# A change to a kernel

A Trainium2 kernel in raw Bass. Each change is traced through the code before it is run; then its result is given, and at the end why.

## The inputs

From the reference program:

~~~python
D_MODEL = 1024
BATCH = 1
SEQ = 1024
DEPTH = 1
HEAD_DIM = 64
ATTN_HEADS = 8
ATTN_KV_HEADS = 2
ATTN_GROUP = ATTN_HEADS // ATTN_KV_HEADS
WINDOW = 128
ATTN_WIDTH = ATTN_HEADS * HEAD_DIM
ATTN_KV_WIDTH = ATTN_KV_HEADS * HEAD_DIM
RET_HEADS = 4
RET_HEAD_DIM = 128
RET_WIDTH = RET_HEADS * RET_HEAD_DIM
RET_CHUNK = 128
PEER_HEADS = 8
PEER_N_KEYS = 128
PEER_N_EXPERTS = PEER_N_KEYS * PEER_N_KEYS
PEER_QUERY_DIM = 256
PEER_HALF_DIM = PEER_QUERY_DIM // 2
PEER_TOPK = 16
PEER_BLOCK = 128
DEEPNORM_ALPHA = (2 * DEPTH) ** 0.25
DEEPNORM_BETA = (8 * DEPTH) ** -0.25
LN_EPS = 1e-5
GN_EPS = 1e-5
IN_SPLITS = (ATTN_WIDTH, ATTN_KV_WIDTH, ATTN_KV_WIDTH, RET_WIDTH, RET_WIDTH, RET_WIDTH, RET_WIDTH, D_MODEL, D_MODEL)
IN_WIDTH = sum(IN_SPLITS)
V_COLUMN_GROUPS = (2, 5)
kernel_name = "hybrid_swa_retention_peer_deepnorm"
_drawn_inputs = setup_inputs
def setup_inputs(seed: int = 0) -> dict:
    key = jax.random.key(seed)
    ks = jax.random.split(key, 16)
    f32 = jnp.float32
    def normal(k, shape, scale):
        return jax.random.normal(k, shape, f32) * scale
    col_scale = np.concatenate([np.full((w,), DEEPNORM_BETA if i in V_COLUMN_GROUPS else 1.0, np.float32)
                                for i, w in enumerate(IN_SPLITS)])
    return {
        "x": normal(ks[0], (BATCH, SEQ, D_MODEL), 1.0),
        "w_in": normal(ks[1], (DEPTH, D_MODEL, IN_WIDTH), D_MODEL ** -0.5) * jnp.asarray(col_scale),
        "attn_sinks": normal(ks[2], (DEPTH, ATTN_HEADS), 0.5),
        "ret_gn_gain": 1.0 + normal(ks[3], (DEPTH, RET_WIDTH), 0.02),
        "w_attn_branch": normal(ks[4], (DEPTH, ATTN_WIDTH, D_MODEL), DEEPNORM_BETA * ATTN_WIDTH ** -0.5),
        "w_ret_branch": normal(ks[5], (DEPTH, RET_WIDTH, D_MODEL), DEEPNORM_BETA * RET_WIDTH ** -0.5),
        "w_out": normal(ks[6], (DEPTH, D_MODEL, D_MODEL), DEEPNORM_BETA * D_MODEL ** -0.5),
        "ln_mix_gain": 1.0 + normal(ks[7], (DEPTH, D_MODEL), 0.02),
        "ln_mix_bias": normal(ks[8], (DEPTH, D_MODEL), 0.02),
        "w_peer_query": normal(ks[9], (DEPTH, D_MODEL, PEER_HEADS * PEER_QUERY_DIM), D_MODEL ** -0.5),
        "peer_sub_keys": normal(ks[10], (DEPTH, 2, PEER_N_KEYS, PEER_HALF_DIM), PEER_HALF_DIM ** -0.5),
        "peer_down": normal(ks[11], (DEPTH, PEER_N_EXPERTS, D_MODEL), D_MODEL ** -0.5),
        "peer_up": normal(ks[12], (DEPTH, PEER_N_EXPERTS, D_MODEL), DEEPNORM_BETA),
        "ln_ffn_gain": 1.0 + normal(ks[13], (DEPTH, D_MODEL), 0.02),
        "ln_ffn_bias": normal(ks[14], (DEPTH, D_MODEL), 0.02),
    }
def setup_inputs(seed=0):
    import zlib
    import numpy as np
    out = dict(_drawn_inputs(seed))
    spreads = {}
    factors = {'attn_sinks': 4.683, 'ret_gn_gain': 5.16, 'ln_ffn_gain': 2.741, 'ln_ffn_bias': 2.873}
    for name, (base, spread) in spreads.items():
        noise = np.random.default_rng([zlib.crc32(name.encode()), seed]).standard_normal(out[name].shape)
        drawn = base * np.exp(spread * noise) if base else spread * noise
        out[name] = __import__('jax').numpy.asarray(drawn.astype(out[name].dtype))
    for name, factor in factors.items():
        out[name] = (out[name] * factor).astype(out[name].dtype)
    return out
~~~

## The kernel

This version passes the check below. Parts that the changes do not touch are left out, as marked.

~~~python
from contextlib import ExitStack
import concourse.bass as bass
import numpy as np
from concourse import mybir
F32 = mybir.dt.float32
U32 = mybir.dt.uint32
ALU = mybir.AluOpType
ACT = mybir.ActivationFunctionType
AX = mybir.AxisListType.X
P = 128
D = 1024
KD = D // P
S = 1024
TILES = 2
NT = TILES * P
BLOCKS = S // NT
HD, KVH, GROUP = 64, 2, 4
AH = KVH * GROUP
RH = 4
PH, TOPK, NK = 8, 16, 128
SLOTS = PH * TOPK
ALPHA = float(2.0 ** 0.25)
EPS = 1e-5
FAR = 1.0e30
LOWEST = -3.0e38
RING = 10
PAIR = 2
GROUPS = TILES * SLOTS // PAIR
TGROUPS = SLOTS // PAIR
_ROUNDS = -(-GROUPS // (RING // PAIR))
_SHORT = _ROUNDS * (RING // PAIR) - GROUPS
PLACE = [j for r in range(_ROUNDS) for j in range(RING // PAIR - ((r + 1) * _SHORT // _ROUNDS > r * _SHORT // _ROUNDS))]
WRING = 3
BANKS = 6
PICKS = ["rows", "columns", "softmax"]
PARTS = (
    [("kv",), ("qa", 0), ("qa", 1), ("scores", 0, 0), ("qr", 0), ("turn", 0, 0), ("scores", 0, 1),
     ("qr", 1), ("pv", 0, 0), ("turn", 0, 1), ("scores", 1, 0), ("kr", 0), ("pv", 0, 1), ("turn", 1, 0),
     ("scores", 1, 1), ("kr", 1), ("pv", 1, 0), ("turn", 1, 1), ("vr", 0), ("pv", 1, 1), ("vr", 1),
     ("gr", 0), ("ret_scores", 0), ("gr", 1), ("ret_out", 0), ("gate", 0), ("ret_turn", 0),
     ("ret_scores", 1), ("gate", 1), ("ret_out", 1), ("ret_turn", 1)]
    + [p for m in range(0, KD, 2)
       for p in ([("gate", m), ("gate", m + 1)] if m else []) + [("branch", m), ("branch", m + 1)]]
    + [("out", n) for n in range(4)] + [("norm", 0), ("x1turn", 0), ("norm", 1), ("x1turn", 1)]
    + [p for h in range(PH) for p in (("query", h), ("halves", h))]
    + [("pick", 0, s) for s in PICKS] + [("publish",)]
)
TAIL = tuple([("rank", h) for h in range(PH)] + [("pick", 1, s) for s in PICKS])
TAIL_EVERY = 2
TAIL_GROUPS = TAIL_EVERY * len(TAIL)
_LONG = ("halves", "kv", "qa", "qr", "kr", "vr", "gr", "gate", "out", "query", "scores", "ret_out", "norm")
EFFORT = np.cumsum([4 if p[0] in _LONG or p[0] == "pick" else 2 for p in PARTS]).tolist()
PAIRS = [p for p in PARTS if p[0] in ("kv", "qa", "qr", "kr", "vr", "gr", "gate", "out", "query")
         or (p[0] == "branch" and p[1] % 2 == 0)]
PAIR_AT = {p: n for n, p in enumerate(PAIRS)}
for _m in range(1, KD, 2):
    PAIR_AT[("branch", _m)] = PAIR_AT[("branch", _m - 1)]
USES = []
# ... lines 59 to 61 left out
USE_AT = {u: n for n, u in enumerate(USES)}
LAST_USE = [USE_AT[(p[0], p[1] + 1, 0) if p[0] == "branch" else (*p, 0)] for p in PAIRS]
BANK_USES = [len(range(b, len(USES), BANKS)) for b in range(BANKS)]
BUF_PAIRS = [len(range(b, len(PAIRS), WRING)) for b in range(WRING)]
C_IDENT, C_DIST, C_RMASK, C_QDEC, C_KDEC, C_IOTA, C_END = np.cumsum([0, P, 2 * P, RH * P, RH * P, RH, TOPK]).tolist()
R_MG, R_MB, R_FG, R_FB, R_GN, R_SINK, R_END = np.cumsum([0, D, D, D, D, RH * P, AH]).tolist()
def log_gammas():
    return np.log1p(-(2.0 ** (-5.0 - np.arange(RH, dtype=np.float32)))).astype(np.float32)
# ... lines 70 to 75 left out
    pos = np.arange(P, dtype=np.float32)
# ... lines 77 to 83 left out
def build(nc, xT_d, xn_d, w_d, keys_d, const_d, par_d, rows_d, out_d):
    slopes = [float(2.0 ** (-8.0 * (h + 1) / AH)) for h in range(AH)]
    chunk_decay = [float(np.exp(np.float32(P) * g)) for g in log_gammas()]
    with ExitStack() as ctx:
        def sb(name, shape, dt=F32):
            return ctx.enter_context(nc.sbuf_tensor(name, shape, dt))
        def sem(name):
            return ctx.enter_context(nc.semaphore(name))
        ps = ctx.enter_context(nc.psum_tensor("ps", [P, 8, 512], F32))
# ... lines 93 to 99 left out
        iota = const[:, C_IOTA:C_END]
# ... lines 101 to 103 left out
        rows = sb("rows", [P, RING, 2, D])
# ... lines 105 to 127 left out
        onehot = gates[:, :, :, :].rearrange("p a b n -> p (a b n)").rearrange("p (s a) -> p s a", a=TOPK)
# ... lines 129 to 138 left out
        idxf, posf = (qd[:, 2 * i:2 * i + 2, :] for i in range(2))
        part_e = ret[:, 0:2 * SLOTS].rearrange("p (a s) -> p a s", a=2)
        posu = ret[:, 2 * SLOTS:].bitcast(U32).rearrange("p (a s) -> p a s", a=2)
        topv = sb("topv", [P, PH, TOPK])
        topp = sb("topp", [P, SLOTS], U32)
# ... lines 144 to 149 left out
        hdot = sb("hdot", [P, 2, PAIR])
        hact = sb("hact", [P, 2, PAIR])
        diag = sb("diag", [P, 2, PAIR, P])
# ... lines 153 to 167 left out
        mix_step, fin_step = sem("mix_step"), sem("fin_step")
        published = sem("published")
        gathered = [sem(f"gathered{b}") for b in range(RING)]
        dots_done, gelu_done, diag_ready = sem("dots_done"), sem("gelu_done"), sem("diag_ready")
        up_done, acc_read = sem("up_done"), sem("acc_read")
# ... lines 173 to 175 left out
        def at(b, per, n):
            return b * per + n
        def started(b):
            return not isinstance(b, int) or b > 0
        def filled(b, *use):
            return at(b, len(USES), USE_AT[use] + 1)
        def bank_no(*use):
            return USE_AT[use] % BANKS
        def bank_of(*use):
            return ps[:, bank_no(*use), :]
        def free(b, *use):
            return at(b, BANK_USES[bank_no(*use)], USE_AT[use] // BANKS + 1)
        def stands(b, *uses):
            last = {bank_no(*u): u for u in sorted(uses, key=USE_AT.get)}
            return [(emptied[n], free(b, *u) + 1) for n, u in last.items()]
        def buffer(g, i):
            return PLACE[g] * PAIR + i
        def arrived(b, g):
            return at(b, 16 * PLACE.count(PLACE[g]), 16 * PLACE[:g + 1].count(PLACE[g]))
        def used_before(b, g):
            n = max([m for m in range(g) if PLACE[m] == PLACE[g]], default=None)
            if n is None:
                return at(b, GROUPS, max(m for m in range(GROUPS) if PLACE[m] == PLACE[g]) + 1 - GROUPS) if started(b) else None
            return at(b, GROUPS, n + 1)
        def settle(eng):
            eng.sem_inc(passed[eng is pool_engine], 1)
        def spread(g, mix, done):
            if g < TAIL_GROUPS:
                return
            share = EFFORT[-1] * (g - TAIL_GROUPS + 1) / (GROUPS - TAIL_GROUPS - 4)
            goal = sum(effort <= share for effort in EFFORT)
            while done[0] < goal:
                next(mix)
                done[0] += 1
        block = ctx.enter_context(nc.Block())
        @block.sync
        def _(sp):
            def loads(b):
                if started(b):
                    sp.wait_ge(bank_full, at(b, len(USES), 0))
                sp.dma_start(xT[:, :, :], xT_d[bass.ds(b, 1)].rearrange("b p k n -> (b p) k n")).then_inc(xT_landed, 16)
                for n, pair in enumerate(PAIRS):
                    if n >= WRING:
                        sp.wait_ge(bank_full, at(b, len(USES), LAST_USE[n - WRING] + 1))
                    elif started(b):
                        last = max(m for m in range(len(PAIRS)) if m % WRING == n)
                        sp.wait_ge(bank_full, at(b - 1, len(USES), LAST_USE[last] + 1))
                    sp.dma_start(weights[:, n % WRING].rearrange("p u k c -> p (u k c)"),
                                 w_d[n]).then_inc(landed[n % WRING], 16)
                    if isinstance(b, int) and n == 0:
                        sp.dma_start(const[:, :], const_d).then_inc(const_landed, 16)
                    if isinstance(b, int) and n == WRING - 1:
                        sp.dma_start(par[:, :], par_d).then_inc(par_landed, 16)
                        sp.dma_start(keys[:, :, :], keys_d).then_inc(keys_landed, 16)
                    if pair == ("gate", 5):
                        sp.wait_ge(bank_full, filled(b, "ret_turn", 1, 0))
                        sp.dma_start(x1n[:, :, :],
                                     xn_d[bass.ds(b, 1)].rearrange("b p t d -> (b p) t d")).then_inc(xn_landed, 16)
            loads(0)
            with sp.Fori(1, BLOCKS) as b:
                loads(b)
        @block.gpsimd
        def _(pool):
            def gathers(b):
                for g in range(GROUPS):
                    t, s0 = g // TGROUPS, (g % TGROUPS) * PAIR
                    if g % TGROUPS == 0:
                        pool.wait_ge(published, at(b, TILES, t + 1))
                    if used_before(b, g) is not None:
                        pool.wait_ge(up_done, used_before(b, g))
                        settle(pool)
                    for i in range(PAIR):
                        buf = buffer(g, i)
                        pool.indirect_dma_start(
                            out=rows[:, buf].rearrange("p a d -> p (a d)"), out_offset=None, in_=rows_d,
                            in_offset=bass.IndirectOffsetOnAxis(ap=expert[:, t, s0 + i:s0 + i + 1], axis=0),
                        ).then_inc(gathered[buf], 16)
            gathers(0)
            with pool.Fori(1, BLOCKS) as b:
                gathers(b)
        @block.scalar
        def _(act):
            def copy(out, use, b, scale=1.0, part=None):
                act.wait_ge(bank_full, filled(b, *use))
                bank = bank_of(*use)
                act.activation(out, bank if part is None else bank[part], ACT.Copy, scale=scale).then_inc(emptied[bank_no(*use)], 1)
            def mixer(b, parts=PARTS):
                for part in parts:
                    kind, *pos = part
                    if kind == "qa":
                        i = pos[0]
                        if i == 0 and started(b):
                            act.wait_ge(published, at(b, TILES, 0))
                        copy(qT[:, 2 * i:2 * i + 2, :].rearrange("p j n -> p (j n)"), (*part, 0), b, HD ** -0.5)
                    elif kind in ("qr", "kr"):
# ... lines 271 to 274 left out
                    elif kind == "scores":
                        c, h = pos
                        n = c * KVH + h
                        lo = P if isinstance(b, int) and b == 0 and c == 0 else 0
                        act.wait_ge(max_ready, at(b, 2 * KVH, n + 1))
                        for j in range(GROUP):
                            act.activation(probs[:, j, lo:], probs[:, j, lo:], ACT.Exp, bias=small[:, 4 + j:5 + j],
                                           accum_out=small[:, 12 + j:13 + j])
                        act.activation(small[:, 16:20], small[:, 8:12], ACT.Exp).then_inc(exp_done, 1)
                    elif kind == "turn":
                        c, h = pos
                        for k in range(2):
                            copy(probsT[:, k, :], (*part, k), b)
                    elif kind == "pv":
                        c, h = pos
                        half = slice(HD * h, HD * h + HD)
                        act.wait_ge(bank_full, filled(b, *part, 0))
                        bank = bank_of(*part, 0)
                        act.activation(attnT[half, :, c * P:c * P + P],
                                             bank[half].rearrange("p (j n) -> p j n", j=GROUP), ACT.Copy).then_inc(emptied[bank_no(*part, 0)], 1)
                    elif kind in ("gr", "gate"):
                        n = pos[0]
                        act.wait_ge(bank_full, filled(b, *part, 0))
                        bank = bank_of(*part, 0)
                        if kind == "gate":
                            for bank_emptied, turn in stands(b, ("branch", n - 2, 0) if n >= 2 else ("gr", n, 0)):
                                act.wait_ge(bank_emptied, turn)
                        elif started(b):
                            for bank_emptied, turn in stands(b - 1, ("branch", KD - 2 + n, 0)):
                                act.wait_ge(bank_emptied, turn)
                        ins = act.activation(gates[:, n % 2].rearrange("p a n -> p (a n)"), bank, ACT.Exp, scale=-1.0)
                        if kind == "gate":
# ... lines 307 to 309 left out
                    elif kind == "ret_turn":
                        c = pos[0]
                        act.wait_ge(bank_full, filled(b, *part, 0))
                        bank = bank_of(*part, 0)
                        act.activation(retT[:, :, c * P:c * P + P],
                                             bank.rearrange("p (h n) -> p h n", h=RH), ACT.Copy).then_inc(emptied[bank_no(*part, 0)], 1)
                    elif kind == "x1turn":
                        t = pos[0]
                        for i in range(2):
                            act.wait_ge(bank_full, filled(b, *part, i))
                            bank = bank_of(*part, i)
                            act.activation(xT[:, 4 * i:4 * i + 4, t * P:t * P + P],
                                                 bank.rearrange("p (k n) -> p k n", k=4), ACT.Copy).then_inc(emptied[bank_no(*part, i)], 1)
                    elif kind == "halves":
                        h = pos[0]
                        act.wait_ge(bank_full, filled(b, *part, 0))
                        bank = bank_of(*part, 0)
                        act.activation(kept[:, h].rearrange("p a n -> p (a n)"), bank[:, 2 * NK:], ACT.Copy).then_inc(scores_kept, 1)
                    elif kind == "query":
                        copy(queryT[:, :, :].rearrange("p a n -> p (a n)"), (*part, 0), b)
                    elif kind == "pick" and pos[1] == "softmax":
                        t = pos[0]
                        act.wait_ge(gdiff_ready, at(b, TILES, t + 1))
                        act.activation(topv[:, :, :], topv[:, :, :], ACT.Exp).then_inc(gexp_done, 1)
                    yield
            def peer(b, mix):
                done = [0]
                tail = mixer(b, TAIL)
                for g in range(GROUPS):
                    act.wait_ge(dots_done, at(b, GROUPS, g + 1))
                    if g > 1:
                        act.wait_ge(diag_ready, at(b, GROUPS, g - 1))
                    act.activation(hact[:, g % 2, :], hdot[:, g % 2, :], ACT.Gelu).then_inc(gelu_done, 1)
                    if g < TAIL_GROUPS and g % TAIL_EVERY == 0:
                        next(tail)
                    if mix:
                        spread(g, mix, done)
                    if g == TGROUPS + 12:
                        store(b, 0)
                store(b, 1)
            def store(b, t):
                act.wait_ge(out_ready, at(b, TILES, t + 1))
                act.dma_start(out_d[bass.ds(b, 1), t].rearrange("b p d -> (b p) d"), y[:, :]).then_inc(stored, 16)
            act.sem_inc(stored, 16)
            for _ in mixer(0):
                pass
            with act.Fori(0, BLOCKS - 1) as b:
                peer(b, mixer(b + 1))
            peer(BLOCKS - 1, None)
            act.wait_ge(stored, 16 * (TILES * BLOCKS + 1))
        @block.tensor
        def _(pe):
            def mixer(b, parts=PARTS):
                for part in parts:
                    kind, *pos = part
# ... lines 365 to 518 left out
                                                 queryT[:, half, t * P:t * P + P], keys[:, half, :],
                                                 start=True, stop=True)
                        last.then_inc(bank_full, 1)
                    yield
            def up(b, g):
                t, s0 = g // TGROUPS, (g % TGROUPS) * PAIR
                if g == TGROUPS:
                    pe.wait_ge(acc_read, at(b, TILES, 1))
                pe.wait_ge(diag_ready, at(b, GROUPS, g + 1))
                for i in range(PAIR):
                    buf = buffer(g, i)
                    for n in range(2):
                        last = pe.matmul(acc[:, n * 512:n * 512 + 512], diag[:, g % 2, i, :],
                                         rows[:, buf, 1, n * 512:n * 512 + 512],
                                         start=s0 + i == 0, stop=s0 + i == SLOTS - 1, skip_group_check=True)
                last.then_inc(up_done, 1)
            def peer(b, mix):
                done = [0]
                for g in range(GROUPS):
                    if mix:
                        spread(g, mix, done)
                    if g:
                        up(b, g - 1)
                up(b, GROUPS - 1)
            for _ in mixer(0):
                pass
            with pe.Fori(0, BLOCKS - 1) as b:
                peer(b, mixer(b + 1))
            peer(BLOCKS - 1, None)
        @block.vector
        def _(dve):
            def mixer(b, parts=PARTS):
                chain = 0 if parts is PARTS else MIX_STEPS
                def count():
                    nonlocal chain
                    chain += 1
                    return at(b, MIX_STEPS + TAIL_STEPS, chain)
                def top16(vals, ids, src, scratch):
                    dve.max(vals[:, 0:8], src).then_inc(mix_step, 1)
                    dve.wait_ge(mix_step, count())
                    settle(dve)
                    dve.max_index(ids[:, 0:8], vals[:, 0:8], src)
                    dve.match_replace(scratch, vals[:, 0:8], src, LOWEST).then_inc(mix_step, 1)
                    dve.wait_ge(mix_step, count())
                    settle(dve)
                    dve.max(vals[:, 8:16], scratch).then_inc(mix_step, 1)
                    dve.wait_ge(mix_step, count())
                    settle(dve)
                    return dve.max_index(ids[:, 8:16], vals[:, 8:16], scratch)
                def combine(t, h):
                    sums = cand[:, h % 2, :]
                    dve.tensor_tensor(sums.rearrange("p (i j) -> p i j", i=TOPK),
                                      val[:, t, 0, h].unsqueeze(2).to_broadcast([P, TOPK, TOPK]),
                                      val[:, t, 1, h].unsqueeze(1).to_broadcast([P, TOPK, TOPK]), ALU.add).then_inc(mix_step, 1)
                    dve.wait_ge(mix_step, count())
                    settle(dve)
                    top16(topv[:, h, :], topp[:, h * TOPK:(h + 1) * TOPK], sums, rest[:, 0, :]).then_inc(mix_step, 1)
                    dve.wait_ge(mix_step, count())
                    settle(dve)
                for part in parts:
# ... lines 579 to 588 left out
                    elif kind == "scores":
# ... lines 590 to 602 left out
                        for bank_emptied, turn in stands(b, (*part, 0), (*part, 1)):
                            dve.wait_ge(bank_emptied, turn)
                        dve.tensor_reduce(small[:, 0:4], probs[:, :, lo:], AX, ALU.max).then_inc(mix_step, 1)
                        dve.wait_ge(mix_step, count())
                        sinks = par[:, R_SINK + h * GROUP:R_SINK + (h + 1) * GROUP]
                        dve.tensor_tensor(small[:, 0:4], small[:, 0:4], sinks, ALU.max).then_inc(mix_step, 1)
                        dve.wait_ge(mix_step, count())
                        dve.tensor_scalar(small[:, 4:8], small[:, 0:4], -1.0, None, ALU.mult)
                        dve.tensor_tensor(small[:, 8:12], sinks, small[:, 0:4], ALU.subtract).then_inc(max_ready, 1)
                        dve.wait_ge(exp_done, at(b, 2 * KVH, c * KVH + h + 1))
                        dve.tensor_tensor(small[:, 20:24], small[:, 12:16], small[:, 16:20], ALU.add).then_inc(mix_step, 1)
                        dve.wait_ge(mix_step, count())
                        dve.reciprocal(small[:, 24:28], small[:, 20:24]).then_inc(mix_step, 1)
# ... lines 616 to 626 left out
                    elif kind == "gr":
# ... lines 628 to 631 left out
                        dve.wait_ge(swish_exp, at(b, 2, i + 1))
                        dve.tensor_scalar(e, e, 1.0, None, ALU.add).then_inc(mix_step, 1)
                        dve.wait_ge(mix_step, count())
                        dve.reciprocal(e, e).then_inc(mix_step, 1)
# ... lines 636 to 652 left out
                    elif kind == "ret_scores":
# ... lines 654 to 662 left out
                        for bank_emptied, turn in stands(b, ("qr", 0, 0), ("qr", 1, 0)):
                            dve.wait_ge(bank_emptied, turn)
                        dve.tensor_tensor(qd[:, :, :], qrT[:, :, c * P:c * P + P], qdec, ALU.mult).then_inc(qd_ready, 1)
                    elif kind == "ret_out":
                        c = pos[0]
# ... lines 668 to 685 left out
                        for bank_emptied, turn in stands(b, (*part, 0), ("gr", 0, 0), ("gr", 1, 0)):
                            dve.wait_ge(bank_emptied, turn)
                        dve.tensor_tensor(ret[:, :], ret[:, :], swish[:, c, :], ALU.mult).then_inc(ret_ready, 1)
                        dve.wait_ge(bank_full, filled(b, *part, 1))
                        bank = bank_of(*part, 1)
# ... lines 691 to 695 left out
                    elif kind == "branch":
# ... lines 697 to 699 left out
                        g = gates[:, m % 2].rearrange("p a n -> p (a n)")
                        dve.tensor_tensor(g, g, bank, ALU.mult).then_inc(mix_step, 1)
                        dve.wait_ge(mix_step, count())
                        ins = dve.tensor_tensor(merged[:, m, :], g[:, 0:NT], g[:, NT:], ALU.add)
                        ins.then_inc(emptied[bank_no(*part, 0)], 1)
                    elif kind == "out":
# ... lines 706 to 711 left out
                        dve.scalar_tensor_tensor(out=to, in0=to, scalar=ALPHA,
                                                       in1=bank.rearrange("p (t n) -> p t n", t=TILES),
                                                       op0=ALU.mult, op1=ALU.add).then_inc(emptied[bank_no(*part, 0)], 1)
                    elif kind == "norm":
                        t = pos[0]
# ... lines 717 to 726 left out
                        dve.tensor_scalar(x1n[:, t, :], x1n[:, t, :], mv[:, 0, 0:1], rstd[:, 0:1],
                                               ALU.subtract, ALU.mult).then_inc(mix_step, 1)
                        dve.wait_ge(mix_step, count())
                        dve.tensor_tensor(x1n[:, t, :], x1n[:, t, :], par[:, R_MG:R_MB], ALU.mult).then_inc(mix_step, 1)
                        dve.wait_ge(mix_step, count())
                        dve.tensor_tensor(x1n[:, t, :], x1n[:, t, :], par[:, R_MB:R_FG], ALU.add).then_inc(x1_ready, 1)
                    elif kind == "halves":
                        h = pos[0]
                        dve.wait_ge(scores_kept, at(b, PH, h + 1))
                        bank = bank_of(*part, 0)
                        settle(dve)
# ... lines 738 to 743 left out
                        h = pos[0]
                        for half in range(2):
                            top16(val[:, 1, half, h, :], idx[:, 1, half, h, :], kept[:, h, half, :],
                                  rest[:, half, 0:NK])
                        combine(1, h)
                    elif kind == "pick":
                        t, s = pos
                        if s == "rows":
                            dve.tensor_copy(idxf[:, :, :], idx[:, t].rearrange("p a h k -> p a (h k)")).then_inc(mix_step, 1)
                            dve.wait_ge(mix_step, count())
                        if s in ("rows", "columns"):
                            a = int(s == "columns")
                            dve.tensor_scalar(posu[:, a, :], topp[:, :], *((4, None, ALU.logical_shift_right)
                                                   if a == 0 else (TOPK - 1, None, ALU.bitwise_and))).then_inc(mix_step, 1)
                            dve.wait_ge(mix_step, count())
                            dve.tensor_copy(posf[:, a, :], posu[:, a, :]).then_inc(mix_step, 1)
                            dve.wait_ge(mix_step, count())
                            for part_no in range(2):
                                slots = slice(part_no * SLOTS // 2, (part_no + 1) * SLOTS // 2)
                                dve.tensor_tensor(onehot, posf[:, a, slots].unsqueeze(2).to_broadcast([P, SLOTS // 2, TOPK]),
                                                  iota.unsqueeze(1).to_broadcast([P, SLOTS // 2, TOPK]), ALU.is_equal).then_inc(mix_step, 1)
                                dve.wait_ge(mix_step, count())
                                hot = onehot.rearrange("p (h s) a -> p h s a", h=PH // 2)
                                ids = idxf[:, a, slots].rearrange("p (h a) -> p h a", h=PH // 2)
                                dve.tensor_tensor(hot, hot, ids.unsqueeze(2).to_broadcast([P, PH // 2, TOPK, TOPK]), ALU.mult).then_inc(mix_step, 1)
                                dve.wait_ge(mix_step, count())
                                dve.tensor_reduce(part_e[:, a, slots], onehot, AX, ALU.add).then_inc(mix_step, 1)
                                dve.wait_ge(mix_step, count())
                        else:
                            dve.scalar_tensor_tensor(out=expert_next[:, t, :], in0=part_e[:, 0, :], scalar=float(NK),
                                                     in1=part_e[:, 1, :], op0=ALU.mult, op1=ALU.add)
                            dve.tensor_copy(gsum[:, 0, :], topv[:, :, 0]).then_inc(mix_step, 1)
                            dve.wait_ge(mix_step, count())
                            dve.tensor_tensor(topv[:, :, :], topv[:, :, :],
                                              gsum[:, 0, :].unsqueeze(2).to_broadcast([P, PH, TOPK]),
                                              ALU.subtract).then_inc(gdiff_ready, 1)
                            dve.wait_ge(gexp_done, at(b, TILES, t + 1))
                            dve.tensor_reduce(gsum[:, 0, :], topv[:, :, :], AX, ALU.add).then_inc(mix_step, 1)
                            dve.wait_ge(mix_step, count())
                            dve.reciprocal(gsum[:, 1, :], gsum[:, 0, :]).then_inc(mix_step, 1)
                            dve.wait_ge(mix_step, count())
                            dve.tensor_tensor(gate_next[:, t, :].rearrange("p (h k) -> p h k", h=PH), topv[:, :, :],
                                                   gsum[:, 1, :].unsqueeze(2).to_broadcast([P, PH, TOPK]), ALU.mult).then_inc(mix_step, 1)
                            dve.wait_ge(mix_step, count())
                    elif kind == "publish":
# ... lines 789 to 792 left out
            def inverse_root(step, count, out, var, tmp):
                dve.tensor_scalar(var, var, EPS, None, ALU.add).then_inc(step, 1)
                dve.wait_ge(step, count())
                dve.tensor_scalar(tmp.bitcast(U32), var.bitcast(U32), 1, None, ALU.logical_shift_right).then_inc(step, 1)
                dve.wait_ge(step, count())
                dve.tensor_scalar(out.bitcast(U32), tmp.bitcast(U32), -1.0, float(0x5F3759DF), ALU.mult, ALU.add).then_inc(step, 1)
                dve.wait_ge(step, count())
                for _ in range(3):
                    dve.scalar_tensor_tensor(out=tmp, in0=out, scalar=-0.5, in1=out, op0=ALU.mult, op1=ALU.mult).then_inc(step, 1)
                    dve.wait_ge(step, count())
                    dve.tensor_tensor(tmp, tmp, var, ALU.mult).then_inc(step, 1)
                    dve.wait_ge(step, count())
                    dve.scalar_tensor_tensor(out=out, in0=tmp, scalar=1.5, in1=out, op0=ALU.add, op1=ALU.mult).then_inc(step, 1)
                    dve.wait_ge(step, count())
            def publish(t):
                dve.tensor_copy(gate[:, t, :], gate_next[:, t, :])
                dve.tensor_copy(x1[:, t, :], x1n[:, t, :])
                dve.tensor_copy(expert[:, t, :], expert_next[:, t, :]).then_inc(published, 1)
            def finish(b, t):
                n = 0
                def count():
                    nonlocal n
                    n += 1
                    return at(b, FIN_STEPS * TILES, FIN_STEPS * t + n)
                dve.wait_ge(up_done, at(b, GROUPS, TGROUPS * (t + 1)))
                dve.wait_ge(stored, at(b, 16 * TILES, 16 * (t + 1)))
                dve.scalar_tensor_tensor(out=y[:, :], in0=x1[:, t, :], scalar=ALPHA, in1=acc,
                                         op0=ALU.mult, op1=ALU.add).then_inc(acc_read, 1)
                dve.wait_ge(acc_read, at(b, TILES, t + 1))
                for i in range(2):
                    ins = dve.bn_stats(fstats[:, i, :], y[:, i * 512:i * 512 + 512])
                ins.then_inc(fin_step, 1)
                dve.wait_ge(fin_step, count())
                settle(dve)
                dve.bn_aggr(fmv[:, :], fstats[:, :, :].rearrange("p a s -> p (a s)")).then_inc(fin_step, 1)
                dve.wait_ge(fin_step, count())
                inverse_root(fin_step, count, frstd[:, :], fmv[:, 1:2], roottmp[:, 0:1])
                dve.tensor_scalar(y[:, :], y[:, :], fmv[:, 0:1], frstd[:, 0:1], ALU.subtract, ALU.mult).then_inc(fin_step, 1)
                dve.wait_ge(fin_step, count())
                dve.tensor_tensor(y[:, :], y[:, :], par[:, R_FG:R_FB], ALU.mult).then_inc(fin_step, 1)
                dve.wait_ge(fin_step, count())
                dve.tensor_tensor(y[:, :], y[:, :], par[:, R_FB:R_GN], ALU.add).then_inc(out_ready, 1)
                assert n == FIN_STEPS
            MIX_STEPS, TAIL_STEPS, FIN_STEPS = 218, 109, 16
            def dots(b, g):
                t = g // TGROUPS
                for i in range(PAIR):
                    buf = buffer(g, i)
                    dve.wait_ge(gathered[buf], arrived(b, g))
                    ins = dve.tensor_tensor_reduce(rows[:, buf, 0, :], rows[:, buf, 0, :], x1[:, t, :], 1.0, 0.0,
                                                   ALU.mult, ALU.add, hdot[:, g % 2, i:i + 1])
                ins.then_inc(dots_done, 1)
            def diagonals(b, g):
                t, s0 = g // TGROUPS, (g % TGROUPS) * PAIR
                dve.wait_ge(gelu_done, at(b, GROUPS, g + 1))
                if g > 1:
                    dve.wait_ge(up_done, at(b, GROUPS, g - 1))
                for i in range(PAIR):
                    ins = dve.tensor_scalar(diag[:, g % 2, i, :], ident, hact[:, g % 2, i:i + 1],
                                            gate[:, t, s0 + i:s0 + i + 1], ALU.mult, ALU.mult)
                ins.then_inc(diag_ready, 1)
            def peer(b, mix):
                done = [0]
                tail = mixer(b, TAIL)
                for g in range(GROUPS):
                    dots(b, g)
                    if g:
                        diagonals(b, g - 1)
                    if g < TAIL_GROUPS:
                        if g % TAIL_EVERY == 0:
                            next(tail)
                    elif g == TAIL_GROUPS:
                        publish(1)
                    if mix:
                        spread(g - 1, mix, done)
                    if g == TGROUPS + 1:
                        finish(b, 0)
                diagonals(b, GROUPS - 1)
                finish(b, 1)
            for bank in range(BANKS):
                dve.sem_inc(emptied[bank], 1)
            dve.memset(small[:, :], 0.0)
            dve.memset(probs[:, :, :], 0.0)
            dve.memset(kT[:, 2, :], 0.0)
            dve.memset(v[:, 2, :], 0.0)
            dve.memset(state[:, :], 0.0).then_inc(state_zeroed, 1)
            dve.wait_ge(state_zeroed, 1)
            for _ in mixer(0):
                pass
            with dve.Fori(0, BLOCKS - 1) as b:
                peer(b, mixer(b + 1))
            peer(BLOCKS - 1, None)
def kernel(**inputs):
    import numpy as _np
    import concourse.bacc as _bacc
    from concourse import mybir as _mybir
    from concourse.bass_utils import run_bass_kernel_spmd as _run
    a = {k: _np.asarray(v) for k, v in inputs.items()}
    x = a["x"][0]
    splits = _np.cumsum([0, AH * HD, KVH * HD, KVH * HD, RH * P, RH * P, RH * P, RH * P, D, D])
    qa, ka, va, qr, kr, vr, gr, ga, gb = (a["w_in"][0][:, splits[i]:splits[i + 1]] for i in range(9))
    def unit(w):
        return w.reshape(-1, P, P).transpose(1, 0, 2)
    heads = _np.concatenate([_np.r_[j * HD:(j + 1) * HD, (j + GROUP) * HD:(j + GROUP + 1) * HD] for j in range(GROUP)])
    qa = qa[:, heads]
    wa, wr = a["w_attn_branch"][0][heads], a["w_ret_branch"][0]
    wo, wq = a["w_out"][0], a["w_peer_query"][0]
    def col(w, n):
        return unit(w[:, n * P:(n + 1) * P])
    def pair(p):
        kind, i = p[0], p[1] if len(p) > 1 else 0
        if kind == "kv":
            return col(ka, 0), col(va, 0)
        if kind == "gate":
            return col(ga, i), col(gb, i)
        if kind == "branch":
            return tuple(_np.concatenate([col(wa, m), col(wr, m)], axis=1) for m in (i, i + 1))
        w = {"qa": qa, "qr": qr, "kr": kr, "vr": vr, "gr": gr, "out": wo, "query": wq}[kind]
        return col(w, 2 * i), col(w, 2 * i + 1)
    weights = _np.stack([_np.stack(pair(p), axis=1).reshape(P, 2 * D) for p in PAIRS])
    par = _np.concatenate([a[n][0] for n in ("ln_mix_gain", "ln_mix_bias", "ln_ffn_gain", "ln_ffn_bias",
                                             "ret_gn_gain", "attn_sinks")])
    arrays = {
        "xT_dram": x.T.reshape(KD, P, BLOCKS, NT).transpose(2, 1, 0, 3),
        "xn_dram": x.reshape(BLOCKS, TILES, P, D).transpose(0, 2, 1, 3),
        "weights_dram": weights,
        "keys_dram": a["peer_sub_keys"][0].transpose(2, 0, 1),
        "const_dram": constants(),
        "par_dram": _np.broadcast_to(par, (P, len(par))),
        "rows_dram": _np.concatenate([a["peer_down"][0], a["peer_up"][0]], axis=1),
    }
    arrays = {k: _np.ascontiguousarray(v) for k, v in arrays.items()}
    nc = _bacc.Bacc("TRN2", target_bir_lowering=False, num_devices=1)
    args = [nc.dram_tensor(k, v.shape, _mybir.dt.from_np(v.dtype), kind="ExternalInput").ap()
            for k, v in arrays.items()]
    out = nc.dram_tensor("out_dram", (BLOCKS, TILES, P, D), F32, kind="ExternalOutput").ap()
    build(nc, *args, out)
    r = _run(nc, [arrays], core_ids=[0])
    return r.results[0]["out_dram"].reshape(1, S, D)
~~~

## The check

Each version is built for the chip and then run in the instruction-level simulator with its race detector on. The run must end, and the outputs must be finite and agree with the reference within bounds. A version can fail by a data race, a semaphore race, a deadlock, NaN or inf, wrong values, a read of memory that it has not written, or a refusal by the build. The simulator fills memory that was never written with NaN and refuses most reads of bytes that still belong to an earlier tile. The race detector takes semaphore waits and drains, with what follows from them, as order. Queue order serves between TensorE's matmuls and transposes, except in the row-tile case below; on another engine it does not order a compute instruction's write after an earlier compute instruction's read, whatever the distance. It also counts as data races, when nothing orders them, two engines on one PSUM bank and 32-partition quadrant, reads included; two matmuls from different row tiles of one tiling mode into one bank and quadrant; and two Pool instructions in which different Q7 cores both read or both write the same 16 partitions, the cores being counted from each operand's start partition. A wait on an engine's compute instruction covers its earlier compute instructions. Most reads of SBUF or PSUM bytes last written under another tensor's name are refused, padding included.

## Change 1, to the kernel above

~~~diff
--- before.py
+++ after.py
@@ -32,7 +32,7 @@
 PLACE = [j for r in range(_ROUNDS) for j in range(RING // PAIR - ((r + 1) * _SHORT // _ROUNDS > r * _SHORT // _ROUNDS))]
 WRING = 3
 BANKS = 6
-PICKS = ["rows", "columns", "softmax"]
+PICKS = [("rows", 0), ("rows", 1), ("columns", 0), ("columns", 1), ("softmax", 0)]
 PARTS = (
     [("kv",), ("qa", 0), ("qa", 1), ("scores", 0, 0), ("qr", 0), ("turn", 0, 0), ("scores", 0, 1),
      ("qr", 1), ("pv", 0, 0), ("turn", 0, 1), ("scores", 1, 0), ("kr", 0), ("pv", 0, 1), ("turn", 1, 0),
@@ -43,11 +43,14 @@
        for p in ([("gate", m), ("gate", m + 1)] if m else []) + [("branch", m), ("branch", m + 1)]]
     + [("out", n) for n in range(4)] + [("norm", 0), ("x1turn", 0), ("norm", 1), ("x1turn", 1)]
     + [p for h in range(PH) for p in (("query", h), ("halves", h))]
-    + [("pick", 0, s) for s in PICKS] + [("publish",)]
+    + [("pick", 0, *s) for s in PICKS] + [("publish",)]
 )
-TAIL = tuple([("rank", h) for h in range(PH)] + [("pick", 1, s) for s in PICKS])
-TAIL_EVERY = 2
-TAIL_GROUPS = TAIL_EVERY * len(TAIL)
+TAIL = tuple([("rank", h) for h in range(PH)] + [("pick", 1, *s) for s in PICKS])
+HEAD = 5
+TAIL_AT = [HEAD + 2 * h for h in range(PH)] + [HEAD + 2 * PH + n for n in range(len(PICKS))]
+TAIL_END = TAIL_AT[-1] + 1
+AHEAD = 3
+MIX_END = GROUPS - 7
 _LONG = ("halves", "kv", "qa", "qr", "kr", "vr", "gr", "gate", "out", "query", "scores", "ret_out", "norm")
 EFFORT = np.cumsum([4 if p[0] in _LONG or p[0] == "pick" else 2 for p in PARTS]).tolist()
 PAIRS = [p for p in PARTS if p[0] in ("kv", "qa", "qr", "kr", "vr", "gr", "gate", "out", "query")
@@ -199,11 +202,11 @@
             return at(b, GROUPS, n + 1)
         def settle(eng):
             eng.sem_inc(passed[eng is pool_engine], 1)
-        def spread(g, mix, done):
-            if g < TAIL_GROUPS:
-                return
-            share = EFFORT[-1] * (g - TAIL_GROUPS + 1) / (GROUPS - TAIL_GROUPS - 4)
+        def spread(g, mix, done, ahead=False):
+            share = EFFORT[-1] * (g - TAIL_END + 1) / (MIX_END - TAIL_END)
             goal = sum(effort <= share for effort in EFFORT)
+            if ahead:
+                goal = max(goal, min(AHEAD, g - TAIL_END + AHEAD + 1))
             while done[0] < goal:
                 next(mix)
                 done[0] += 1
@@ -332,30 +335,39 @@
                         act.wait_ge(gdiff_ready, at(b, TILES, t + 1))
                         act.activation(topv[:, :, :], topv[:, :, :], ACT.Exp).then_inc(gexp_done, 1)
                     yield
-            def peer(b, mix):
+            def gelu(b, g):
+                act.wait_ge(dots_done, at(b, GROUPS, g + 1))
+                if g > 1 or started(b):
+                    act.wait_ge(diag_ready, at(b, GROUPS, g - 1))
+                act.activation(hact[:, g % 2, :], hdot[:, g % 2, :], ACT.Gelu).then_inc(gelu_done, 1)
+            def head(b):
+                for g in range(HEAD):
+                    gelu(b, g)
+                if started(b):
+                    store(b - 1, 1)
+            def body(b, mix):
                 done = [0]
                 tail = mixer(b, TAIL)
-                for g in range(GROUPS):
-                    act.wait_ge(dots_done, at(b, GROUPS, g + 1))
-                    if g > 1:
-                        act.wait_ge(diag_ready, at(b, GROUPS, g - 1))
-                    act.activation(hact[:, g % 2, :], hdot[:, g % 2, :], ACT.Gelu).then_inc(gelu_done, 1)
-                    if g < TAIL_GROUPS and g % TAIL_EVERY == 0:
+                for g in range(HEAD, GROUPS):
+                    gelu(b, g)
+                    if g in TAIL_AT:
                         next(tail)
                     if mix:
-                        spread(g, mix, done)
-                    if g == TGROUPS + 12:
+                        spread(g - 1, mix, done)
+                    if g == TGROUPS + 8:
                         store(b, 0)
-                store(b, 1)
             def store(b, t):
                 act.wait_ge(out_ready, at(b, TILES, t + 1))
                 act.dma_start(out_d[bass.ds(b, 1), t].rearrange("b p d -> (b p) d"), y[:, :]).then_inc(stored, 16)
             act.sem_inc(stored, 16)
             for _ in mixer(0):
                 pass
+            head(0)
             with act.Fori(0, BLOCKS - 1) as b:
-                peer(b, mixer(b + 1))
-            peer(BLOCKS - 1, None)
+                body(b, mixer(b + 1))
+                head(b + 1)
+            body(BLOCKS - 1, None)
+            store(BLOCKS - 1, 1)
             act.wait_ge(stored, 16 * (TILES * BLOCKS + 1))
         @block.tensor
         def _(pe):
@@ -522,8 +534,8 @@
                     yield
             def up(b, g):
                 t, s0 = g // TGROUPS, (g % TGROUPS) * PAIR
-                if g == TGROUPS:
-                    pe.wait_ge(acc_read, at(b, TILES, 1))
+                if g % TGROUPS == 0 and (g or started(b)):
+                    pe.wait_ge(acc_read, at(b, TILES, g // TGROUPS))
                 pe.wait_ge(diag_ready, at(b, GROUPS, g + 1))
                 for i in range(PAIR):
                     buf = buffer(g, i)
@@ -532,19 +544,25 @@
                                          rows[:, buf, 1, n * 512:n * 512 + 512],
                                          start=s0 + i == 0, stop=s0 + i == SLOTS - 1, skip_group_check=True)
                 last.then_inc(up_done, 1)
-            def peer(b, mix):
+            def head(b):
+                if started(b):
+                    up(b - 1, GROUPS - 1)
+                for g in range(HEAD - 1):
+                    up(b, g)
+            def body(b, mix):
                 done = [0]
-                for g in range(GROUPS):
+                for g in range(HEAD, GROUPS):
                     if mix:
-                        spread(g, mix, done)
-                    if g:
-                        up(b, g - 1)
-                up(b, GROUPS - 1)
+                        spread(g, mix, done, ahead=True)
+                    up(b, g - 1)
             for _ in mixer(0):
                 pass
+            head(0)
             with pe.Fori(0, BLOCKS - 1) as b:
-                peer(b, mixer(b + 1))
-            peer(BLOCKS - 1, None)
+                body(b, mixer(b + 1))
+                head(b + 1)
+            body(BLOCKS - 1, None)
+            up(BLOCKS - 1, GROUPS - 1)
         @block.vector
         def _(dve):
             def mixer(b, parts=PARTS):
@@ -747,28 +765,27 @@
                                   rest[:, half, 0:NK])
                         combine(1, h)
                     elif kind == "pick":
-                        t, s = pos
-                        if s == "rows":
+                        t, s, side = pos
+                        if (s, side) == ("rows", 0):
                             dve.tensor_copy(idxf[:, :, :], idx[:, t].rearrange("p a h k -> p a (h k)")).then_inc(mix_step, 1)
                             dve.wait_ge(mix_step, count())
                         if s in ("rows", "columns"):
                             a = int(s == "columns")
-                            dve.tensor_scalar(posu[:, a, :], topp[:, :], *((4, None, ALU.logical_shift_right)
-                                                   if a == 0 else (TOPK - 1, None, ALU.bitwise_and))).then_inc(mix_step, 1)
+                            slots = slice(side * SLOTS // 2, (side + 1) * SLOTS // 2)
+                            dve.tensor_scalar(posu[:, a, slots], topp[:, slots], *((4, None, ALU.logical_shift_right)
+                                              if a == 0 else (TOPK - 1, None, ALU.bitwise_and))).then_inc(mix_step, 1)
                             dve.wait_ge(mix_step, count())
-                            dve.tensor_copy(posf[:, a, :], posu[:, a, :]).then_inc(mix_step, 1)
+                            dve.tensor_copy(posf[:, a, slots], posu[:, a, slots]).then_inc(mix_step, 1)
                             dve.wait_ge(mix_step, count())
-                            for part_no in range(2):
-                                slots = slice(part_no * SLOTS // 2, (part_no + 1) * SLOTS // 2)
-                                dve.tensor_tensor(onehot, posf[:, a, slots].unsqueeze(2).to_broadcast([P, SLOTS // 2, TOPK]),
-                                                  iota.unsqueeze(1).to_broadcast([P, SLOTS // 2, TOPK]), ALU.is_equal).then_inc(mix_step, 1)
-                                dve.wait_ge(mix_step, count())
-                                hot = onehot.rearrange("p (h s) a -> p h s a", h=PH // 2)
-                                ids = idxf[:, a, slots].rearrange("p (h a) -> p h a", h=PH // 2)
-                                dve.tensor_tensor(hot, hot, ids.unsqueeze(2).to_broadcast([P, PH // 2, TOPK, TOPK]), ALU.mult).then_inc(mix_step, 1)
-                                dve.wait_ge(mix_step, count())
-                                dve.tensor_reduce(part_e[:, a, slots], onehot, AX, ALU.add).then_inc(mix_step, 1)
-                                dve.wait_ge(mix_step, count())
+                            dve.tensor_tensor(onehot, posf[:, a, slots].unsqueeze(2).to_broadcast([P, SLOTS // 2, TOPK]),
+                                              iota.unsqueeze(1).to_broadcast([P, SLOTS // 2, TOPK]), ALU.is_equal).then_inc(mix_step, 1)
+                            dve.wait_ge(mix_step, count())
+                            hot = onehot.rearrange("p (h s) a -> p h s a", h=PH // 2)
+                            ids = idxf[:, a, slots].rearrange("p (h a) -> p h a", h=PH // 2)
+                            dve.tensor_tensor(hot, hot, ids.unsqueeze(2).to_broadcast([P, PH // 2, TOPK, TOPK]), ALU.mult).then_inc(mix_step, 1)
+                            dve.wait_ge(mix_step, count())
+                            dve.tensor_reduce(part_e[:, a, slots], onehot, AX, ALU.add).then_inc(mix_step, 1)
+                            dve.wait_ge(mix_step, count())
                         else:
                             dve.scalar_tensor_tensor(out=expert_next[:, t, :], in0=part_e[:, 0, :], scalar=float(NK),
                                                      in1=part_e[:, 1, :], op0=ALU.mult, op1=ALU.add)
@@ -818,6 +835,7 @@
                 dve.wait_ge(stored, at(b, 16 * TILES, 16 * (t + 1)))
                 dve.scalar_tensor_tensor(out=y[:, :], in0=x1[:, t, :], scalar=ALPHA, in1=acc,
                                          op0=ALU.mult, op1=ALU.add).then_inc(acc_read, 1)
+                yield
                 dve.wait_ge(acc_read, at(b, TILES, t + 1))
                 for i in range(2):
                     ins = dve.bn_stats(fstats[:, i, :], y[:, i * 512:i * 512 + 512])
@@ -827,13 +845,15 @@
                 dve.bn_aggr(fmv[:, :], fstats[:, :, :].rearrange("p a s -> p (a s)")).then_inc(fin_step, 1)
                 dve.wait_ge(fin_step, count())
                 inverse_root(fin_step, count, frstd[:, :], fmv[:, 1:2], roottmp[:, 0:1])
+                yield
                 dve.tensor_scalar(y[:, :], y[:, :], fmv[:, 0:1], frstd[:, 0:1], ALU.subtract, ALU.mult).then_inc(fin_step, 1)
                 dve.wait_ge(fin_step, count())
                 dve.tensor_tensor(y[:, :], y[:, :], par[:, R_FG:R_FB], ALU.mult).then_inc(fin_step, 1)
                 dve.wait_ge(fin_step, count())
                 dve.tensor_tensor(y[:, :], y[:, :], par[:, R_FB:R_GN], ALU.add).then_inc(out_ready, 1)
                 assert n == FIN_STEPS
-            MIX_STEPS, TAIL_STEPS, FIN_STEPS = 218, 109, 16
+                yield
+            MIX_STEPS, TAIL_STEPS, FIN_STEPS = 222, 113, 16
             def dots(b, g):
                 t = g // TGROUPS
                 for i in range(PAIR):
@@ -845,30 +865,37 @@
             def diagonals(b, g):
                 t, s0 = g // TGROUPS, (g % TGROUPS) * PAIR
                 dve.wait_ge(gelu_done, at(b, GROUPS, g + 1))
-                if g > 1:
+                if g > 1 or started(b):
                     dve.wait_ge(up_done, at(b, GROUPS, g - 1))
                 for i in range(PAIR):
                     ins = dve.tensor_scalar(diag[:, g % 2, i, :], ident, hact[:, g % 2, i:i + 1],
                                             gate[:, t, s0 + i:s0 + i + 1], ALU.mult, ALU.mult)
                 ins.then_inc(diag_ready, 1)
-            def peer(b, mix):
-                done = [0]
-                tail = mixer(b, TAIL)
-                for g in range(GROUPS):
+            def head(b):
+                output = finish(b - 1, 1) if started(b) else None
+                for g in range(HEAD):
                     dots(b, g)
                     if g:
                         diagonals(b, g - 1)
-                    if g < TAIL_GROUPS:
-                        if g % TAIL_EVERY == 0:
-                            next(tail)
-                    elif g == TAIL_GROUPS:
+                    elif started(b):
+                        diagonals(b - 1, GROUPS - 1)
+                    if output and 1 <= g <= 3:
+                        next(output)
+            def body(b, mix):
+                done = [0]
+                tail = mixer(b, TAIL)
+                output = finish(b, 0)
+                for g in range(HEAD, GROUPS):
+                    dots(b, g)
+                    diagonals(b, g - 1)
+                    if g in TAIL_AT:
+                        next(tail)
+                    if g == TAIL_END:
                         publish(1)
                     if mix:
                         spread(g - 1, mix, done)
-                    if g == TGROUPS + 1:
-                        finish(b, 0)
-                diagonals(b, GROUPS - 1)
-                finish(b, 1)
+                    if TGROUPS + 1 <= g <= TGROUPS + 3:
+                        next(output)
             for bank in range(BANKS):
                 dve.sem_inc(emptied[bank], 1)
             dve.memset(small[:, :], 0.0)
@@ -879,9 +906,14 @@
             dve.wait_ge(state_zeroed, 1)
             for _ in mixer(0):
                 pass
+            head(0)
             with dve.Fori(0, BLOCKS - 1) as b:
-                peer(b, mixer(b + 1))
-            peer(BLOCKS - 1, None)
+                body(b, mixer(b + 1))
+                head(b + 1)
+            body(BLOCKS - 1, None)
+            diagonals(BLOCKS - 1, GROUPS - 1)
+            for _ in finish(BLOCKS - 1, 1):
+                pass
 def kernel(**inputs):
     import numpy as _np
     import concourse.bacc as _bacc
~~~

### Trace

1. Hunks in order.
   - `PICKS` gets five (name, side) entries. `TAIL_AT`, `TAIL_END`, `HEAD`, `AHEAD` and `MIX_END` replace `TAIL_EVERY` and `TAIL_GROUPS`.
   - `spread` gets a new share and an `ahead` floor.
   - ACT: `peer` becomes `gelu`, `head` and `body`. The store of tile 1 moves to the next `head`, and `spread` takes g-1. This touches `hact`, `hdot`, `y`, `stored`.
   - PE: `up` waits on `acc_read` at every tile start but block 0's first. `up(b-1, 127)` moves across the block edge, touching `acc`, `diag`, `rows`.
   - DVE: picks are split by side (`posu`, `posf`, `onehot`, `part_e`). `finish` becomes a generator with three yields. Step constants become 222 and 113. `head` and `body` carry `diagonals(b-1, 127)` and `finish(b-1, 1)` across the edge.

2. Constants. GROUPS = 128, TGROUPS = 64, five places, 26 rounds. Rounds 12 and 25 are short (four groups). Round 12 is groups 60..63 and round 25 is 124..127, so places 0..3 are last used by 124..127 and place 4 by 123. `TAIL_AT` = 5,7,...,19 and 21..25, which is 13 entries for 13 tail parts. `TAIL_END` = 26, `MIX_END` = 121.

3. Does `spread` finish the mixer exactly? The share is full when g+1-26 >= 95, so at g = 120. ACT and DVE pass g-1, hence complete at step 121. PE completes at step 120. Below 26 the share is at most 0 and the goal is 0. PE's floor min(3, g-22) gives 1, 2, 3 at g = 23, 24, 25. The goal never exceeds the number of parts, and each part yields once.

4. Step counts. The old picks count 1+8+8 = 17 steps before softmax. The new ones count (1+5)+5+5+5 = 21. The difference is 4: 218+4 = 222 and 109+4 = 113. `finish` has stats 1, aggregate 1, `inverse_root` 3+9 = 12, and two at the end: 16. The assert holds.

5. Split picks. Side 0 writes slots 0..63 of `posu`, `posf` and `part_e`; side 1 writes 64..127. `idxf` is filled once at ("rows", 0) and read by all four. Side 1 overwrites `onehot` after side 0's reduce was waited for. ACT tests `pos[1] == "softmax"`, still index 1 of (t, s, side). Could ACT overwrite `gates` (under `onehot`) between split picks? ACT's "gr" follows its `qa` 0, which waits for `published` at(b+1, 2, 0), and that includes `publish(1)` at DVE step 26, after every tail pick. Closed.

6. DVE and ACT at the block edge, with B = b+1. `dots(B,0)` rewrites `hdot[0]`, read by `gelu(b,126)`; `diagonals(b,126)` at step 127 waited for it. `dots(B,1)` follows `diagonals(b,127)`, which waits for gelu 127. `gelu(B,0)` overwrites `hact[0]` after `diag_ready` >= 128B-1, covering `diagonals(b,126)`. `gelu(B,1)` needs 128B, covering 127. `diagonals(B,0)` waits for `up_done` >= 128B-1, so `up(b,126)` has released `diag[0]`; `diagonals(B,1)` waits for 128B. The added `or started(b)` supplies these; block 0 has no earlier reader.

7. Accumulator. `up(B,0)` starts a new sum in `acc` while `finish(b,1)` reads it. PE waits for `acc_read` at(B,2,0) = 2B, reached only by the `scalar_tensor_tensor` of `finish(b,1)`. That one waits for `up_done` 128B, met by PE's first `head` instruction group. At g = 64 the wait is 2b+1, from `finish(b,0)` at DVE step 65. Neither access meets the other in the two banks.

8. Can the edge deadlock? Gather (B,0) needs `up(b,124)`, (B,1) needs 125, (B,2) needs 126, all issued in PE's body. Gather (B,3) needs `up(b,127)`, which needs only `diagonals(b,127)` at DVE step 0. DVE step 1 then runs the first chunk of `finish(b,1)`, releasing `up(B,0)`. Gather (B,4) needs 123. No cycle there.

9. Middle trip, g = 65. PE does `spread(65)` and then `up(64)`, which needs `acc_read`. DVE step 65 needs only `up(62)` for `diagonals(64)`. If PE's spread needs parts that DVE and ACT reach at step 66, they need `diagonals(65)`, so `up(63)`, issued already. Gather 66 has place 2, last used by 62. The general step g has the same slack: diag g needs `up(g-2)`, and ACT's g-1 argument matches DVE's.

10. PE's ahead parts at 23..25 are `kv`, `qa` 0 and `qa` 1. They write mixer banks, whose previous uses were emptied before the prior body ended, and read `xT` and weights, loaded after all earlier uses. The PE lines are left out; no printed line makes these parts depend on a tail step.

11. `y` and `stored`. `finish(b,1)` waits for 16(2b+2), so `store(b,0)` has landed. `store(b,1)` follows `gelu(B,4)` and waits for `out_ready` 2b+2, from DVE step 3. `finish(B,0)` at step 65 waits for 16(2B+1), all of `store(b,1)`. Each store is issued only after the previous one was waited for through DVE, so no 16 can be met by mixed increments. The Trainium skill's DMA page says only the full 16 shows landed data, and these waits use full counts. After the loop the last store and the wait for 16*9 remain.

12. Between chunks `y`, `fmv`, `frstd` and `fstats` persist. The first chunk leaves its write unwaited, but the second opens with the `acc_read` wait. The second ends on waits, so `roottmp` is free. The Trainium skill warns that a Vector read after write needs a semaphore; each has one.

13. `publish` order. `x1[:,1]`, `gate[:,1]` and `expert[:,1]` are rewritten at step 26 of B; the last readers, `diagonals(b,127)` and `finish(b,1)`, ran in `head` and were followed by waits. Pool's reads of expert 1 completed, since `dots(b,127)` waited for `gathered`. Tile 0 is rewritten at step 121, after `finish(b,0)`. Pool waits for that publish first. The lines of part `publish` are left out, with the same order around them.

14. Indices: `store(b - 1, 1)` with b+1 gives `bass.ds((b+1)-1, 1)`, a register expression in range 0..2, of the kind loop arithmetic already uses in waits.

15. Weighing. The riskiest new access is `up(B,0)` overwriting `acc` beside `finish(b,1)`, closed by `pe.wait_ge(acc_read, at(b, TILES, g // TGROUPS))`. The residue is the unseen PE waits behind the ahead parts and the ds expression. The forecast is a pass.

Verdict before the run: it passes the check (chance of passing: 88 in 100).

### Result

The version passed the check.

## Why change 1 passed

A near version failed with a data race:

~~~text
RaceCondition: Single-core race (core 0)
WRITE(diag) without proper synchronization with prior op READ(diag) which is PE instruction #2202, but this WRITE is only synchronized with PE instructions through #2200.
Prior Instruction I-7136 :  PE Matmult out=[dt.float32@ps_set+3584:[[4096, 128], [1, 512]]] in=[dt.float32@rows_set+9728:[[20480, 128], [1, 512]], dt.float32@diag_set:[[512, 128], [1, 128]]] start_tensor_calc=False stop_tensor_calc=False tile_size=(128, 128) tile_position=(0, 0) 
[cut]
~~~

From that version to this one:

~~~diff
--- before.py
+++ after.py
@@ -338,5 +338,5 @@
             def gelu(b, g):
                 act.wait_ge(dots_done, at(b, GROUPS, g + 1))
-                if g > 1:
+                if g > 1 or started(b):
                     act.wait_ge(diag_ready, at(b, GROUPS, g - 1))
                 act.activation(hact[:, g % 2, :], hdot[:, g % 2, :], ACT.Gelu).then_inc(gelu_done, 1)
@@ -866,5 +866,5 @@
                 t, s0 = g // TGROUPS, (g % TGROUPS) * PAIR
                 dve.wait_ge(gelu_done, at(b, GROUPS, g + 1))
-                if g > 1:
+                if g > 1 or started(b):
                     dve.wait_ge(up_done, at(b, GROUPS, g - 1))
                 for i in range(PAIR):
~~~

The easiest break is where one block's last groups meet the next block's first, because `head(b)` now builds new diagonals before all of the previous block's `up` work is done. `diagonals(b,0)` writes `diag[:, 0]`, last read by `up(b-1,126)`. On DVE, `diagonals(b-1,127)` comes just before and waits only for `up_done` = 128b-2, which covers group 125. `finish(b-1,1)` waits for 128b only afterwards. With `if g > 1 or started(b):`, the wait for `at(b, GROUPS, -1)` = 128b-1 covers group 126.

The near version had `if g > 1:` here, and its message fits this place. The PE read has `rows_set+9728`, which is buffer 4, up half, columns from 512. `ps_set+3584` is bank 7, and `diag_set` without offset is slot 0. Buffer 4 is place 2, used by group 126, so #2202 is likely its second matmul, and "only synchronized with PE instructions through #2200" matches the end of group 125. The message does not print the DVE write.

The rule comes from the message: a write over bytes another engine reads must be synchronized with that read, here by a wait. `diagonals(b,1)` was less exposed, since the first part of `finish(b-1,1)` precedes it and already waits for 128b.

On a chip. No chip run of this version is shown, and a pass in the simulator leaves that open.

The trace in hindsight. The forecast was right. Step 6 decided it: it computed `up_done` >= 128B-1, named `up(b,126)` as the earlier reader of `diag[0]` and quoted the added condition. The near run confirms that edge. Step 15 ranked `acc` as riskiest; no run without that wait is shown.

Step 9 is false in "DVE step 65 needs only `up(62)` for `diagonals(64)`". The same step advances `finish(b, 0)`, whose first part waits for `up_done` of 64 in the block, thus `up(63)`. PE issues that at its step 64, so no cycle arises. Step 7 gives a false number: in its notation `finish(b,1)` waits for `at(b, GROUPS, 128)` = 128B, not 128b; its conclusion stands, since that count is met by `up(b,127)`, the first work of PE's `head`.

Step 10 rested on left-out PE lines and step 13 partly on the left-out publish part. Step 14 took the `bass.ds` expression on likeness. The pass settles these for the simulator.

To carry over. When a loop is rotated so that one block's last work overlaps the next block's first, check every wait skipped for small group numbers, and compute the value it needs from the previous block's last user of each two-deep buffer.
